# A change to a kernel

A Trainium2 kernel in raw Bass. Each change is traced through the code before it is run; then its result is given, and at the end why.

## The inputs

From the reference program:

~~~python
D_MODEL = 1024
BATCH = 1
SEQ = 512
DEPTH = 1
ATTN_HEAD_DIM = 64
ATTN_WIDTH = D_MODEL // 2
ATTN_HEADS = ATTN_WIDTH // ATTN_HEAD_DIM
GLA_HEADS = 4
GLA_VAL_WIDTH = D_MODEL // 2
GLA_KEY_WIDTH = GLA_VAL_WIDTH // 2
GLA_DK = GLA_KEY_WIDTH // GLA_HEADS
GLA_DV = GLA_VAL_WIDTH // GLA_HEADS
GLA_GATE_RANK = 16
GLA_TAU = 16.0
GLA_CHUNK = 64
MIX_WIDTH = ATTN_WIDTH + GLA_VAL_WIDTH
IN_SPLITS = (ATTN_WIDTH, ATTN_WIDTH, ATTN_WIDTH,
             GLA_KEY_WIDTH, GLA_KEY_WIDTH, GLA_VAL_WIDTH, GLA_VAL_WIDTH, 2 * GLA_GATE_RANK)
IN_WIDTH = sum(IN_SPLITS)
DILATED_BRANCHES = ((128, 1), (512, 4), (2048, 16))
HALF_SPAN = 64
T5_BUCKETS = 32
T5_MAX_DISTANCE = 1024
NEG_INF = -1e30
N_EXPERTS = 32
TOP_K = 4
D_FF = D_MODEL
SWIGLU_LIMIT = 7.0
SWIGLU_ALPHA = 1.702
MOE_BLOCK = 128
NORM_EPS = 1e-5
kernel_name = "hybrid_dilated_attn_gla_moe_encoder"
_drawn_inputs = setup_inputs
def setup_inputs(seed: int = 0) -> dict:
    key = jax.random.key(seed)
    ks = jax.random.split(key, 20)
    f32 = jnp.float32
    nrm = lambda k, shape, s: jax.random.normal(k, shape, f32) * s
    return {
        "x": nrm(ks[0], (BATCH, SEQ, D_MODEL), 1.0),
        "norm1_g": 1.0 + nrm(ks[1], (DEPTH, D_MODEL), 0.02),
        "w_in": nrm(ks[2], (DEPTH, D_MODEL, IN_WIDTH), D_MODEL ** -0.5),
        "rel_bias": nrm(ks[3], (T5_BUCKETS, ATTN_HEADS), 0.5),
        "gla_wg_fwd": nrm(ks[4], (DEPTH, GLA_GATE_RANK, GLA_KEY_WIDTH), GLA_GATE_RANK ** -0.5),
        "gla_bg_fwd": nrm(ks[5], (DEPTH, GLA_KEY_WIDTH), 0.1),
        "gla_wg_bwd": nrm(ks[6], (DEPTH, GLA_GATE_RANK, GLA_KEY_WIDTH), GLA_GATE_RANK ** -0.5),
        "gla_bg_bwd": nrm(ks[7], (DEPTH, GLA_KEY_WIDTH), 0.1),
        "gla_norm_g": 1.0 + nrm(ks[8], (DEPTH, GLA_VAL_WIDTH), 0.02),
        "w_out": nrm(ks[9], (DEPTH, MIX_WIDTH, D_MODEL), MIX_WIDTH ** -0.5),
        "norm2_g": 1.0 + nrm(ks[10], (DEPTH, D_MODEL), 0.02),
        "router_w": nrm(ks[11], (DEPTH, D_MODEL, N_EXPERTS), D_MODEL ** -0.5),
        "router_b": nrm(ks[12], (DEPTH, N_EXPERTS), 0.01),
        "moe_w1": nrm(ks[13], (DEPTH, N_EXPERTS, D_MODEL, 2 * D_FF), D_MODEL ** -0.5),
        "moe_b1": nrm(ks[14], (DEPTH, N_EXPERTS, 2 * D_FF), 0.01),
        "moe_w2": nrm(ks[15], (DEPTH, N_EXPERTS, D_FF, D_MODEL), D_FF ** -0.5),
        "moe_b2": nrm(ks[16], (DEPTH, N_EXPERTS, D_MODEL), 0.01),
        "final_g": 1.0 + nrm(ks[17], (D_MODEL,), 0.02),
    }
def setup_inputs(seed=0):
    import zlib
    import numpy as np
    out = dict(_drawn_inputs(seed))
    spreads = {}
    factors = {'moe_b1': 8.0, 'moe_b2': 8.0, 'final_g': 2.874}
    for name, (base, spread) in spreads.items():
        noise = np.random.default_rng([zlib.crc32(name.encode()), seed]).standard_normal(out[name].shape)
        drawn = base * np.exp(spread * noise) if base else spread * noise
        out[name] = __import__('jax').numpy.asarray(drawn.astype(out[name].dtype))
    for name, factor in factors.items():
        out[name] = (out[name] * factor).astype(out[name].dtype)
    return out
~~~

## The kernel

This version passes the check below. Parts that the changes do not touch are left out, as marked.

~~~python
from contextlib import ExitStack
import numpy as np
import concourse.bass as bass
from concourse import mybir
F32 = mybir.dt.float32
I32 = mybir.dt.int32
U32 = mybir.dt.uint32
ALU = mybir.AluOpType
ACT = mybir.ActivationFunctionType
AX = mybir.AxisListType
P = 128
D, SEQ = 1024, 512
NT, NK = SEQ // P, D // P
HA, DH = 8, 64
NP = HA // 2
HG, DK, DV = 4, 64, 128
CH = 64
NCH = SEQ // CH
# ... lines 19 to 22 left out
E, TOPK, FF = 32, 4, 1024
# ... lines 24 to 26 left out
GR = 32
NG = SLOTS // GR
NJ = P // GR
# ... lines 30 to 38 left out
CI, CU, CO, CIO = 0, 128, 256, 384
# ... lines 40 to 78 left out
def ds_halves(i):
    return (1, 0) if i < 2 else (0, 1)
def pre_jobs():
    jobs = [(("vec",), "v")]
    def turned_n(t):
        return [(("nT", t, q), "a" if t and q else "v") for q in range(2)]
    jobs += turned_n(0) + turned_n(1) + [(("rel", 0), "v"), (("rel", 1), "a")] + turned_n(2) + turned_n(3)
    jobs += [(("gqk", c), "a") for c in range(4)] + [(("gz",), "v")]
    jobs += [(("aq", c), "a") for c in range(4)] + [(("gate", i), "v") for i in range(4)]
    jobs += [(("ak", c), "a") for c in range(4)]
    def scores(i, t):
# ... lines 90 to 100 stand in the diff
        jobs += [(("at", t, par), "v") for par in range(2)] + [(("go", t), "v")]
        if t == 0:
            jobs += [(("pv", 1), "a")]
        jobs += scores(3, t) + [(("o", t, par), "a") for par in range(2)]
    jobs += turned(4, "avav") + turned(5, "avav") + turned(6, "avav") + [(("pv", 2), "a")]
    jobs += turned(7, "avav") + [(("pv", 3), "a")]
# ... lines 107 to 116 stand in the diff
        if t == NT - 1:
            late += [(("xT", t, 0), "a")]
# ... lines 119 to 128 stand in the diff
    ctx = ExitStack()
    def sem(name):
        return ctx.enter_context(nc.semaphore(name))
    SIZE = 53208
    RING = 40960
    mem = ctx.enter_context(nc.sbuf_tensor("mem", [P, SIZE], F32))
    def view(at, *shape, parts=P, dt=F32):
        n = int(np.prod(shape))
        assert at + n <= SIZE
        a = mem[0:parts, at:at + n]
        if dt is not F32:
            a = a.bitcast(dt)
        if len(shape) == 2:
            a = a.rearrange("p (a b) -> p a b", a=shape[0])
        if len(shape) == 3:
            a = a.rearrange("p (a b c) -> p a b c", a=shape[0], b=shape[1])
        if len(shape) == 4:
            a = a.rearrange("p (a b c d) -> p a b c d", a=shape[0], b=shape[1], c=shape[2])
        return a
# ... lines 148 to 152 left out
    win = {"gqk": view(wA, NK, 512), "av": view(wA, NK, 512), "aq": view(wB, NK, 512), "go": view(wB, NK, 512),
           "ak": view(wC, NK, 512), "gv": view(wD, NK, 512)}
    NTt = view(o_nt, NK, SEQ)
    XN = view(o_qk, NT, D)
    QK = view(o_qk, NK, SEQ)
    OS = [QK[:, s, :] for s in (0, 1, 2, 4)]
# ... lines 159 to 166 left out
    ST = view(o_ga, 4, NCH, DV)
    GV = view(o_gv, NT, 512)
# ... lines 169 to 175 left out
    def take(n):
        nonlocal at
        at += n
        return at - n
    RWs = view(take(NK * E), NK, E)
    G2 = view(take(D), D)
    RHS = [view(take(2 * TOPK * E), TOPK, E, 2) for _ in range(2)]
    ONS = [view(take(TOPK * SLOTS), TOPK, SLOTS) for _ in range(2)]
    OHT = [view(take(TOPK * E), TOPK, E) for _ in range(2)]
    LG = view(take(E), E)
    OHV = view(take(TOPK * E), TOPK, E)
    MSEL = view(take(NT * E), NT, E)
# ... lines 188 to 193 stand in the diff
    HB = view(o_l, NG, 2 * FF // NJ)
    SGM = view(o_l + 1536, NG, FF // NJ)
    ACTV = view(o_l + 2304, NG, FF // NJ)
    YB = view(o_l + 2304, NG, D // NJ)
    ATT = view(o_l + 3072, NG, NF, GR)
    o_t = RING + 4096
    TB = view(o_t, 4, TW)
# ... lines 201 to 203 left out
    HT = [view(o_t + NK * P * q, NK, P) for q in range(2)]
# ... lines 205 to 232 left out
    win["gz"] = view(o_gz, NK, 32)
# ... lines 234 to 237 left out
    CF = view(take(NCF), NCF)
# ... lines 239 to 244 left out
    st16 = view(take(16), NT, HG)
# ... lines 246 to 273 left out
    ident = CF[:, CI:CI + P]
# ... lines 275 to 284 left out
    jobs = pre_jobs()
    index = {name: j for j, (name, _, _) in enumerate(jobs)}
    emptied, before = [], []
    count, last = {"v": 0, "a": 0}, {}
    for j, (_, e, b) in enumerate(jobs):
        count[e] += 1
        emptied.append(count[e])
        before.append(last.get(b))
# ... lines 293 to 295 left out
    def bank_of(name):
        return bank[jobs[index[name]][2]]
    def wait_empty(eng, *names):
        most = {}
        for n in names:
            j = index[n]
            most[jobs[j][1]] = max(most.get(jobs[j][1], 0), emptied[j])
        for e, v in most.items():
            eng.wait_ge(bank_empty[e], v)
    def wait_full(eng, name):
        eng.wait_ge(bank_full, index[name] + 1)
# ... lines 307 to 309 left out
    s_win = {k: sem(f"win_{k}_loaded") for k in ("gqk", "gz", "gv", "go", "aq", "ak", "av")}
# ... lines 311 to 321 left out
    s_os = sem("gla_out_ready")
# ... lines 323 to 325 left out
    s_rwg = sem("router_scaled")
# ... lines 327 to 357 left out
    def _(sp):
        def load_x(t):
            sp.dma_start(X[:, t, :], x[t * P:(t + 1) * P, :]).then_inc(s_x[t], 16)
        wv = w_in.rearrange("(k p) n -> p k n", p=P)
        def load_win(name, off, w=512):
            sp.dma_start(win[name], wv[:, :, off:off + w]).then_inc(s_win[name], 16)
# ... lines 364 to 366 left out
        sp.dma_start(win["gqk"][:, 0:NK // 2, :], wv[:, 0:NK // 2, OFF_GQK:OFF_GQK + 512]).then_inc(s_win["gqk"], 16)
        sp.dma_start(win["gqk"][:, NK // 2:NK, :], wv[:, NK // 2:NK, OFF_GQK:OFF_GQK + 512]).then_inc(s_gqk2, 16)
# ... lines 369 to 381 left out
        sp.dma_start(RWs, router_w.rearrange("(k p) e -> p k e", p=P)).then_inc(s_rw, 16)
# ... lines 383 to 391 left out
        wait_full(sp, ("pv", NP - 1))
# ... lines 393 to 395 left out
        wait_full(sp, ("gT", HG - 1))
# ... lines 397 to 405 left out
        for t in range(NT):
            wait_full(sp, ("wo", t, 1))
# ... lines 408 to 414 left out
            sp.dma_start(rows[t], X[:, t, :]).then_inc(s_acc0, 16)
        static_w2(1, 0)
        wait_full(sp, ("x0", 1))
        wait_full(sp, ("tab",))
# ... lines 419 to 421 left out
        def load_w1(q, k, e):
            sp.dma_start(W1[q][:, 2 * k:2 * k + 2, :],
                         w1[bass.ds(e, 1), :, :].rearrange("e (p k) n -> (e p) k n", k=NK)[:, 2 * k:2 * k + 2, :]
                         ).then_inc(s_w1[q][k], 16)
        def load_w2(f, e):
            sp.dma_start(W2[:, 4 * f:4 * f + 4, :],
                         w2[bass.ds(e, 1), :, :].rearrange("e (p f) n -> (e p) f n", f=NF)[:, 4 * f:4 * f + 4, :]
                         ).then_inc(s_w2[f], 16)
        def reload(i, q, place):
            e1 = sp.value_load(EMAP[0:1, bass.ds(2 * i + (q + 1), 1)], min_val=0, max_val=E - 1)
            e2 = sp.value_load(EMAP[0:1, bass.ds(2 * i + (q + 2), 1)], min_val=0, max_val=E - 1)
# ... lines 433 to 452 left out
        e1 = sp.value_load(EMAP[0:1, bass.ds(2 * pairs + 1, 1)], min_val=0, max_val=E - 1)
# ... lines 454 to 464 left out
    def _(pe):
        done = [0]
        def begin(name):
            j = index[name]
            if before[j] is not None:
                wait_empty(pe, jobs[before[j]][0])
            return bank_of(name)
        def full(name, ins):
            assert index[name] == done[0], (name, jobs[done[0]])
            done[0] += 1
            ins.then_inc(bank_full, 1)
# ... lines 476 to 480 left out
        b = begin(("vec",))
        full(("vec",), pe.transpose(b[:, 0:NV], VRW, ident[0:NV, 0:NV]))
        def turned_n(t):
            pe.wait_ge(s_xn, t + 1)
            for q in range(2):
                b = begin(("nT", t, q))
                for c in range(4):
                    k = 4 * q + c
                    m = pe.transpose(b[:, c * P:(c + 1) * P], XN[:, t, k * P:(k + 1) * P], ident)
                full(("nT", t, q), m)
        def half_features(b, c, tokens):
            for k in range(NK):
                if k == NK // 2:
                    pe.wait_ge(s_gqk2, 16)
                m = pe.matmul(b[:, tokens], win["gqk"][:, k, c * P:(c + 1) * P], NTt[:, k, tokens],
                              start=k == 0, stop=k == NK - 1)
            return m
        def features(name, w, c):
            b = begin(name)
            for k in range(NK):
                m = pe.matmul(b[:, :], w[:, k, c * P:(c + 1) * P], NTt[:, k, :], start=k == 0, stop=k == NK - 1)
            full(name, m)
        def tokens(name, w, t):
            b = begin(name)
            for k in range(NK):
                m = pe.matmul(b[:, :], NTt[:, k, t * P:(t + 1) * P], w[:, k, :], start=k == 0, stop=k == NK - 1)
            full(name, m)
# ... lines 508 to 511 left out
        for i in range(2):
            b = begin(("rel", i))
            full(("rel", i), pe.matmul(b[0:HA, :], RX, OH[:, 512 * i:512 * (i + 1)], start=True, stop=True))
        pe.wait_ge(s_win["gqk"], 16)
        wait_empty(pe, *[("nT", t, q) for t in range(2) for q in range(2)])
        firsts = [begin(("gqk", c)) for c in range(2)]
# ... lines 518 to 521 left out
        firsts.append(begin(("gqk", 2)))
        half_features(firsts[2], 2, slice(0, 2 * P))
        wait_empty(pe, *[("nT", t, q) for t in range(2, NT) for q in range(2)])
        for c in range(3):
            full(("gqk", c), half_features(firsts[c], c, slice(2 * P, SEQ)))
        features(("gqk", 3), win["gqk"], 3)
        pe.wait_ge(s_win["gz"], 16)
        b = begin(("gz",))
        for h in range(2):
            for j in range(4):
                k = 4 * h + j
                m = pe.matmul(b[32 * j:32 * (j + 1), :], win["gz"][:, k, :], NTt[:, k, :], start=h == 0, stop=h == 1)
        full(("gz",), m)
        pe.wait_ge(s_win["aq"], 16)
        for c in range(4):
            features(("aq", c), win["aq"], c)
        wait_empty(pe, ("gz",))
        pe.wait_ge(s_wg, 16 * 8)
        for i in range(4):
            b = begin(("gate", i))
            full(("gate", i), pe.matmul(b[:, :], WGt[:, i // 2, (i % 2) * P:(i % 2 + 1) * P], ZT, start=True, stop=True))
        pe.wait_ge(s_win["ak"], 16)
        for c in range(4):
            features(("ak", c), win["ak"], c)
        def scores(i, t):
            if t == 0:
                wait_empty(pe, ("aq", i), ("ak", i))
            for hh in range(2):
                r = slice(DH * hh, DH * hh + DH)
                name = ("s", 2 * i + hh, t)
# ... lines 552 to 560 stand in the diff
            for t in range(NT):
                m = pe.transpose(b[:, t * P:(t + 1) * P], KS[:, i, t * P:(t + 1) * P], ident)
            full(("kst", i), m)
        def state_updates(i):
            wait_empty(pe, ("kst", i), *[("gv", t) for t in range(NT)])
            to = {par: begin(("ds", i, par)) for par in ds_halves(i)}
            m = {}
            for t in range(NT):
                for hh in range(2):
                    h = 2 * (i % 2) + hh
                    for par in ds_halves(i):
                        r = slice(CH * par, CH * par + CH)
                        m[par] = pe.matmul(to[par][DK * hh:DK * hh + DK, t * DV:(t + 1) * DV],
                                           KN[r, i, t, DK * hh:DK * hh + DK], GV[r, t, h * DV:(h + 1) * DV],
                                           start=True, stop=True)
# ... lines 576 to 585 stand in the diff
                b = begin(("pt", h, kb))
                for t in range(NT):
                    m = pe.transpose(b[:, t * P:(t + 1) * P], LP[h][:, t, kb * P:(kb + 1) * P], ident)
                full(("pt", h, kb), m)
        def values(i):
            wait_empty(pe, *[("pt", 2 * i + hh, kb) for hh in range(2) for kb in range(NT)],
                       *[("av", t) for t in range(NT)])
            b = begin(("pv", i))
            for kb in range(NT):
                for hh in range(2):
                    h = 2 * i + hh
                    m = pe.matmul(b[DH * hh:DH * hh + DH, :], AV[:, kb, h * DH:(h + 1) * DH], PT[h][:, kb, :],
                                  start=kb == 0, stop=kb == NT - 1)
            full(("pv", i), m)
        turned(0)
        turned(1)
        scores(2, 0)
        values(0)
        turned(2)
        scores(2, 1)
        turned(3)
        scores(2, 2)
        scores(2, 3)
        def chunk_scores(t):
            if t == 0:
                pe.wait_ge(s_k, 12)
            to = [begin(("at", t, par)) for par in range(2)]
            m = [None, None]
            for fc in range(2):
                for d in range(2):
                    i = 2 * d + fc
                    n = 2 * fc + d
                    for par in range(2):
                        r = slice(DK * par, DK * par + DK)
                        m[par] = pe.matmul(to[par][:, n * P:(n + 1) * P], KD[r, i, t * P:(t + 1) * P],
                                           QD[r, i, t * P:(t + 1) * P], start=True, stop=True)
            for par in range(2):
                full(("at", t, par), m[par])
        def gla_out(t):
            wait_empty(pe, *[("ds", i, par) for i in range(4) for par in range(2)])
            to = [begin(("o", t, par)) for par in range(2)]
            pe.wait_ge(s_abs, t + 1)
            for fc in range(2):
                for par in range(2):
                    h = 2 * fc + par
                    pe.matmul(to[par][:, fc * DV:(fc + 1) * DV], ABS[t % 2][:, par, fc, :],
                              GV[:, t, h * DV:(h + 1) * DV], start=fc == 0, stop=False, skip_group_check=True)
# ... lines 633 to 635 left out
            for fc in range(2):
                col = slice(fc * DV, (fc + 1) * DV)
                for q, (d, half) in enumerate(parts):
                    i, n = 2 * d + fc, 2 * t + half
                    for par in range(2):
                        r = slice(DK * par, DK * par + DK)
                        m[par] = pe.matmul(to[par][CH * half:CH * half + CH, col], QD[r, i, n * CH:(n + 1) * CH],
                                           ST[r, i, n, :], start=False, stop=q == len(parts) - 1, skip_group_check=True)
            for par in range(2):
                full(("o", t, par), m[par])
        pe.wait_ge(s_win["go"], 16)
        for t in range(NT):
            chunk_scores(t)
            tokens(("go", t), win["go"], t)
            if t == 0:
                values(1)
            scores(3, t)
            gla_out(t)
        turned(4)
        turned(5)
# ... lines 656 to 669 stand in the diff
                              start=k == 0, stop=k == NK - 1)
            return m
        def turned_x(t, q):
            wait_empty(pe, ("wo", t, q))
            b = begin(("xT", t, q))
            for c in range(4):
                k = 4 * q + c
                m = pe.transpose(b[:, c * P:(c + 1) * P], X[:, t, k * P:(k + 1) * P], ident)
            full(("xT", t, q), m)
        def logits(b, t, ks):
# ... lines 680 to 685 stand in the diff
            if t:
                pe.matmul(b[:, 0:E], ones, MSUM[t - 2] if t > 1 else MSEL[:, 0, :], start=True, stop=False)
            full(("rank", t), pe.matmul(b[:, 0:E], above, MSEL[:, t, :], start=t == 0, stop=True))
        def first_tokens(t, r):
            if t == 0 and r != 1:
                begin(("x0", r // 2))
            pe.wait_ge(s_oh0, t + 1)
            for j in range(NJ):
                m = pe.matmul(bank_of(("x0", r // 2))[GR * j:GR * (j + 1), (r % 2) * 256:(r % 2) * 256 + 256],
                              OH0[t][:, GR * r:GR * (r + 1)], X[:, t, 256 * j:256 * (j + 1)],
                              start=t == 0 and r != 1, stop=t == NT - 1, skip_group_check=True)
            return m
        tab = bank_of(("tab",))
        def table(t):
            if t == 0:
                begin(("tab",))
            pe.wait_ge(s_rhs, t + 1)
            for a in range(TOPK):
# ... lines 704 to 730 stand in the diff
                    mixed(b, t, 1, range(3, 4))
                    turned_x(t, 0)
                    mixed(b, t, 1, range(4, 6))
                else:
                    mixed(b, t, 1, range(3, 6))
                table(t - 1).then_inc(s_tabm, 1)
                m = mixed(b, t, 1, range(6, NK))
            full(("wo", t, 1), m)
        u = NT - 1
        b = begin(("lg", u))
        wait_empty(pe, ("xT", u, 0))
        logits(b, u, range(0, 4))
# ... lines 743 to 745 left out
        wait_empty(pe, ("xT", u, 1))
        full(("lg", u), logits(b, u, range(4, NK)))
# ... lines 748 to 754 left out
        for r in range(1, NG):
            full(("x0", r // 2), first_tokens(u, r))
        b = begin(("total",))
        pe.matmul(b[:, 0:E], ones, MSUM[u - 2], start=True, stop=False)
        full(("total",), pe.matmul(b[:, 0:E], ones, MSEL[:, u, :], start=False, stop=True))
        def spread():
            b = begin(("rep",))
            wait_empty(pe, ("tab",))
# ... lines 763 to 765 left out
            full(("rep",), m)
# ... lines 767 to 779 left out
        def also():
            return pe.matmul(bank[7][:, 0:4], ident, ident[:, 0:4], start=True, stop=True, skip_group_check=True)
        def first_parts():
            pe.wait_ge(s_w1[0][0], 16)
            for r in range(NG):
# ... lines 785 to 787 left out
                if r == 1:
                    full(("tab",), table(u))
# ... lines 790 to 797 left out
            assert done[0] == len(jobs)
# ... lines 799 to 846 left out
        for j in range(NJ):
            if j:
                pe.wait_ge(s_yb, 2 * NG * pairs + (NG + j))
            pe.matmul(bank[LAST[0][j]][:, 0:D // NJ], ident, XF[:, 0, j * (D // NJ):(j + 1) * (D // NJ)],
# ... lines 851 to 866 left out
    def _(pool):
# ... lines 868 to 880 left out
        pool.memset(MSK[:, 0, bass.ds(0, NCH, CH)], 0.0).then_inc(s_ms, 1)
        pool.memset(MSK[:, 1, bass.ds(CH - 1, NCH, CH)], 0.0).then_inc(s_ms, 1)
# ... lines 883 to 916 left out
        def normed(t):
            for n in range(2):
                half = slice(n * 512, (n + 1) * 512)
                wait_empty(pool, ("wo", t, n))
                pool.tensor_tensor(HN[t % 2][:, half], X[:, t, half], G2[:, half], ALU.mult).then_inc(s_hx, 1)
# ... lines 922 to 954 left out
        with pool.Fori(0, 2 * pairs + 1) as g:
            column = pool.value_load(CMAP[0:1, bass.ds(g, 1)], min_val=0, max_val=COLS - 1)
            pool.tensor_copy(GTC, TAB[:, :, bass.ds(column, 1), 1:2].rearrange("p a b c -> p (a b c)")).then_inc(s_gc, 1)
            rows_of(SI, bass.ds(column, 1)).then_inc(s_si, 1)
            column = pool.value_load(CMAP[0:1, bass.ds(g + 2, 1)], min_val=0, max_val=COLS - 1)
            pool.wait_ge(s_xt, NG * g + 2 * NG)
            gather(bass.ds(column, 1), g + 3)
# ... lines 962 to 969 left out
        column = pool.value_load(CMAP[0:1, bass.ds(2 * pairs + 1, 1)], min_val=0, max_val=COLS - 1)
        pool.tensor_copy(GTC, TAB[:, :, bass.ds(column, 1), 1:2].rearrange("p a b c -> p (a b c)")).then_inc(s_gc, 1)
        pool.tensor_copy(VL, TABI[:, :, bass.ds(column, 1), 0:1].rearrange("p a b c -> p (a b c)")).then_inc(s_vl, 1)
# ... lines 973 to 977 left out
    def _(act):
        def emptied_by(ins):
            ins.then_inc(bank_empty["a"], 1)
        def plain(name, dst, scale=1.0):
            wait_full(act, name)
            emptied_by(act.activation(dst, bank_of(name)[:, :], ACT.Copy, scale=scale))
        def by_tiles(name, k, scale=1.0):
            wait_full(act, name)
            emptied_by(act.activation(MIX[:, k // 4, :, k % 4, :], bank_of(name)[:, :].rearrange("p (t b) -> p t b", t=NT), ACT.Copy,
# ... lines 987 to 993 left out
        act.dma_start(ident, const_f[:, 0:P]).then_inc(s_ident, 16)
# ... lines 995 to 998 left out
        def squared_x(t):
            act.wait_ge(s_x[t], 16)
            act.activation(JUNK, X[:, t, :], ACT.Square, accum_out=st4[:, t:t + 1]).then_inc(s_sq, 1)
            mean_root(t, t + 1)
        def turned_n(t):
            wait_empty(act, ("vec",))
            wait_full(act, ("nT", t, 1))
            for c in range(4):
                k = 4 + c
                ins = act.activation(NTt[:, k, t * P:(t + 1) * P], bank_of(("nT", t, 1))[:, c * P:(c + 1) * P], ACT.Copy,
                                     scale=VT[:, V1 + k:V1 + k + 1])
            emptied_by(ins)
# ... lines 1011 to 1014 left out
        emptied_by(act.activation(RELF[:, 512:1024], bank_of(("rel", 1))[0:HA, :], ACT.Copy))
# ... lines 1016 to 1021 left out
        def gq_or_gk(c):
            plain(("gqk", c), (GQ if c < 2 else GK)[:, c % 2, :], 0.125 if c < 2 else 1.0)
# ... lines 1024 to 1031 left out
        for c in range(4):
            plain(("aq", c), QK[:, c, :], 0.125)
# ... lines 1034 to 1041 left out
        def decays(i):
# ... lines 1043 to 1048 left out
            act.activation(EG[:, i, :], gB[:, i, bass.ds(first, NCH, CH)], ACT.Exp, scale=1.0 / TAU).then_inc(s_ex, 1)
        plain(("ak", 0), QK[:, 4, :])
        decays(0)
        decays(1)
        plain(("ak", 1), QK[:, 5, :])
        decays(2)
        decays(3)
        plain(("ak", 2), QK[:, 6, :])
        plain(("ak", 3), QK[:, 7, :])
        def probs(i, t):
            act.wait_ge(s_neg, NT * i + t + 1)
# ... lines 1060 to 1068 stand in the diff
        for i in range(4):
            wait_full(act, ("kst", i))
            emptied_by(act.activation(KN[:, i, :, :], bank_of(("kst", i))[:, :].rearrange("p (a b) -> p a b", b=P), ACT.Copy))
        act.wait_ge(s_b, 4)
        for t in range(NT):
            probs(1, t)
            plain(("av", t), AV[:, t, :])
        for h in (6, 7):
            bias_rows(h)
        def turned(h, kbs):
            for kb in kbs:
                plain(("pt", h, kb), PT[h][:, kb, :])
        turned(0, range(1, NT))
        turned(1, range(1, NT))
# ... lines 1083 to 1090 stand in the diff
            wait_full(act, ("go", t))
            act.activation(GO[:, t, :], bank_of(("go", t))[:, :], ACT.Sigmoid).then_inc(s_sig0, 1)
            if t == 0:
                by_tiles(("pv", 1), 1)
            probs(3, t)
            for par in range(2):
                wait_full(act, ("o", t, par))
                emptied_by(act.activation(OS[t].rearrange("p (f q e) -> p q f e", f=2, q=2)[:, par, :, :],
# ... lines 1099 to 1106 stand in the diff
        for h in range(HG):
            by_tiles(("gT", h), 4 + h, VT[:, VG + h:VG + h + 1])
        def squares(t, n):
            wait_empty(act, ("wo", t, n))
            act.wait_ge(s_sq, NT + 2 * t + n)
            act.activation(JUNK2, X[:, t, n * 512:(n + 1) * 512], ACT.Square,
                           accum_out=ssq[:, t, n:n + 1]).then_inc(s_sq, 1)
        def turned_x(t):
            wait_full(act, ("xT", t, 0))
            emptied_by(act.activation(HT[t % 2][:, 0:4, :], bank_of(("xT", t, 0))[:, :].rearrange("p (a b) -> p a b", b=P),
                                      ACT.Copy))
        def top_exp(t):
            act.wait_ge(s_exg, t + 1)
            act.activation(GT[:, t, :], GT[:, t, :], ACT.Exp, accum_out=g4[:, t:t + 1]).then_inc(s_exr, 1)
# ... lines 1121 to 1126 stand in the diff
            if t == NT - 1:
                turned_x(t)
                act.activation(DUM[:, 0:1], DUM[:, 1:2], ACT.Sqrt)
            squares(t, 1)
            root(2 + t, st4[:, t:t + 1], EPSt)
            act.wait_ge(s_hx, 2 * t + 2)
            act.wait_ge(s_rs, t + 1)
            act.activation(HN[t % 2], HN[t % 2], ACT.Copy, scale=st4[:, t:t + 1]).then_inc(s_hn, 1)
# ... lines 1135 to 1140 left out
        with act.Fori(0, 2 * pairs + 2) as g:
            following = act.value_load(EMAP[0:1, bass.ds(g + 1, 1)], min_val=0, max_val=E - 1)
            act.wait_ge(s_b1p, g + 1)
            act.dma_start(B1Q[::GR, :], b1[bass.ds(following, 1), :].rearrange("e (j n) -> (e j) n", j=NJ)).then_inc(s_b1, 16)
            act.wait_ge(s_b2p, g + 1)
            act.dma_start(B2Q[::GR, :], b2[bass.ds(following, 1), :].rearrange("e (j n) -> (e j) n", j=NJ)).then_inc(s_b2, 16)
# ... lines 1147 to 1150 left out
            for r in range(NG):
                act.wait_ge(s_yb, NG * g + r + 1)
                act.activation(YN[:, r, :], YB[:, r, :], ACT.Copy, scale=GTC[:, r:r + 1]).then_inc(s_yn, 1)
# ... lines 1154 to 1162 left out
    def _(v):
# ... lines 1164 to 1168 left out
        def emptied_by(ins):
            ins.then_inc(bank_empty["v"], 1)
# ... lines 1171 to 1174 left out
        def normalized(t):
            v.wait_ge(s_sd, t + 1)
            link(v.reciprocal(st4[:, t:t + 1], st4[:, t:t + 1]))
            v.tensor_scalar(XN[:, t, :], X[:, t, :], st4[:, t:t + 1], None, ALU.mult).then_inc(s_xn, 1)
        def turned_n(t, q):
            wait_full(v, ("nT", t, q))
            emptied_by(v.tensor_tensor(NTt[:, 4 * q:4 * q + 4, t * P:(t + 1) * P],
                                       bank_of(("nT", t, q))[:, :].rearrange("p (a b) -> p a b", b=P),
# ... lines 1183 to 1186 left out
        emptied_by(v.tensor_copy(VT, bank_of(("vec",))[:, 0:NV]))
# ... lines 1188 to 1192 left out
        emptied_by(v.tensor_copy(RELF[:, 0:512], bank_of(("rel", 0))[0:HA, :]))
# ... lines 1194 to 1198 left out
        emptied_by(v.tensor_copy(ZT, bank_of(("gz",))[:, :]))
        for i in range(4):
            wait_full(v, ("gate", i))
            emptied_by(v.tensor_scalar(gA[:, i, :], bank_of(("gate", i))[:, :], VT[:, VB + i:VB + i + 1], None, ALU.add))
        def decay_sums(i):
# ... lines 1204 to 1209 left out
            v.tensor_tensor(chunks(KS[:, i, :]), bcast(gB[:, i, bass.ds(first, NCH, CH)], CH), chunks(gB[:, i, :]),
# ... lines 1211 to 1226 left out
        def logits(i, t):
            for h in (2 * i, 2 * i + 1):
                if t == 0:
                    v.wait_ge(s_tb[h % 4], 16 * (h // 4 + 1))
                wait_full(v, ("s", h, t))
                emptied_by(v.tensor_tensor_reduce(
                    out=LP[h][:, t, :], in0=bank_of(("s", h, t))[:, :],
                    in1=TB[:, h % 4, t * P:t * P + SEQ][:, ::-1], scale=1.0, scalar=-3.0e38,
                    op0=ALU.add, op1=ALU.max, accum_out=mx4[:, h % 4, t:t + 1]))
            wait_empty(v, ("s", 2 * i + 1, t))
            pair = slice(2 * (i % 2), 2 * (i % 2) + 2)
            v.tensor_scalar(mx4[:, pair, t], mx4[:, pair, t], -1.0, None, ALU.mult).then_inc(s_neg, 1)
        def normalize(i, t):
            pair = slice(2 * (i % 2), 2 * (i % 2) + 2)
            v.wait_ge(s_p, 2 * (NT * i + t) + 2)
            v.reciprocal(rden[:, pair, t], den4[:, pair, t]).then_inc(s_rd, 1)
            v.wait_ge(s_rd, NT * i + t + 1)
            for h in (2 * i, 2 * i + 1):
                v.tensor_scalar(LP[h][:, t, :], LP[h][:, t, :], rden[:, h % 4, t:t + 1], None, ALU.mult).then_inc(s_pn, 1)
        def states(i):
            back = i >= 2
            wait_full(v, ("ds", i, ds_halves(i)[1]))
            if i == 0:
                v.wait_ge(s_ex, 16)
            order = range(NCH - 1, 0, -1) if back else range(NCH - 1)
            for q, n in enumerate(order):
                add = bank_of(("ds", i, n % 2))[:, (n // 2) * DV:(n // 2 + 1) * DV]
                to = n - 1 if back else n + 1
                if q == 0:
                    ins = v.tensor_copy(ST[:, i, to, :], add)
                else:
                    ins = v.scalar_tensor_tensor(ST[:, i, to, :], ST[:, i, n, :], EG[:, i, n:n + 1], add,
                                                 ALU.mult, ALU.add)
                if q < NCH - 3:
                    link(ins)
                else:
                    emptied_by(ins)
                    wait_empty(v, ("ds", i, n % 2))
        def turned(h, *kbs):
            for kb in kbs:
                wait_full(v, ("pt", h, kb))
                emptied_by(v.tensor_copy(PT[h][:, kb, :], bank_of(("pt", h, kb))[:, :]))
        for t in range(NT):
            logits(0, t)
# ... lines 1271 to 1281 stand in the diff
        turned(2, 0)
# ... lines 1283 to 1292 stand in the diff
                wait_full(v, ("at", t, par))
                if t >= 2:
                    v.wait_ge(s_abs, t - 1)
                for fc in range(2):
                    ins = v.copy_predicated(
                        AB[:, 2 * (t % 2) + par, fc * 256:(fc + 1) * 256].rearrange("p (d c) -> p d c", d=2), mask,
                        bank_of(("at", t, par))[:, fc * 256:(fc + 1) * 256].rearrange("p (d c) -> p d c", d=2))
                    if fc == 0:
                        link(ins)
                emptied_by(ins)
        def gla_squares(t):
            wait_empty(v, ("o", t, 1))
            link(v.tensor_tensor(SQT, OS[t], OS[t], ALU.mult))
            link(v.tensor_reduce(st16[:, t, :], SQT.rearrange("p (h e) -> p h e", h=HG), AX.X, ALU.add))
        v.wait_ge(s_zero, 1)
        v.wait_ge(s_const, 32)
        for t in range(NT):
            masked(t)
            normalize(*((3, t - 1) if t else (2, NT - 1)))
            wait_full(v, ("go", t))
            v.wait_ge(s_sig0, t + 1)
            emptied_by(v.tensor_tensor(GO[:, t, :], GO[:, t, :], bank_of(("go", t))[:, :], ALU.mult))
            logits(3, t)
            if t:
                gla_squares(t - 1)
        def gated(t):
            o3 = OS[t].rearrange("p (h e) -> p h e", h=HG)
            link(v.tensor_tensor(o3, o3, bcast(st16[:, t, :], DV), ALU.mult))
            v.tensor_tensor(OS[t], OS[t], GO[:, t, :], ALU.mult).then_inc(s_os, 1)
        normalize(3, NT - 1)
        turned(4, 1, 3)
        gla_squares(NT - 1)
        v.tensor_scalar(st16, st16, 1.0 / DV, EPS, ALU.mult, ALU.add).then_inc(s_var, 1)
        turned(5, 1, 3)
        wait_empty(v, ("go", NT - 1))
        turned(6, 1, 3)
        v.wait_ge(s_sd, NT + 1)
        link(v.reciprocal(st16, st16))
        gated(0)
        gated(1)
        turned(7, 1, 3)
        gated(2)
# ... lines 1335 to 1340 stand in the diff
        v.tensor_copy(CMAP[:, 0:4], CF[0:1, CIO:CIO + 4]).then_inc(ch_v, 1)
        v.tensor_copy(CJI, CF[:, CJ:CJ + 1]).then_inc(ch_v, 1)
        chain[0] += 3
        def added(t, n):
            wait_full(v, ("wo", t, n))
            emptied_by(v.tensor_tensor(X[:, t, n * 512:(n + 1) * 512], bank_of(("wo", t, n))[:, :],
                                       X[:, t, n * 512:(n + 1) * 512], ALU.add))
# ... lines 1348 to 1353 left out
        def turned_x(t):
            wait_full(v, ("xT", t, 1))
            emptied_by(v.tensor_copy(HT[t % 2][:, 4:8, :], bank_of(("xT", t, 1))[:, :].rearrange("p (a b) -> p a b", b=P)))
        def top4(t):
            wait_full(v, ("lg", t))
            v.wait_ge(s_rs, t + 1)
            emptied_by(v.scalar_tensor_tensor(LG, bank_of(("lg", t))[:, 0:E], st4[:, t:t + 1], RB,
                                              ALU.mult, ALU.add))
            wait_empty(v, ("lg", t))
# ... lines 1363 to 1367 left out
            v.tensor_reduce(MSEL[:, t, :], OHT[t % 2].rearrange("p k e -> p e k"), AX.X, ALU.add).then_inc(s_dt, 1)
# ... lines 1369 to 1372 left out
        def first_slots(t):
            wait_full(v, ("rank", t))
            link(v.scalar_tensor_tensor(RK, bank_of(("rank", t))[:, 0:1], 1.0, MSEL[:, t, 0:1], ALU.add, ALU.mult))
            v.tensor_scalar(OH0[t], CF[:, CSN:CSN + SLOTS], RK, st4[:, t:t + 1],
                            ALU.is_equal, ALU.mult).then_inc(s_oh0, 1)
        def slotted(t):
            emptied_by(v.tensor_tensor(OHV, OHT[t % 2],
                                       bank_of(("rank", t))[:, 0:E].unsqueeze(1).to_broadcast([P, TOPK, E]), ALU.mult))
            wait_empty(v, ("rank", t))
            link(v.tensor_reduce(RA[:, TOPK * t:TOPK * (t + 1)], OHV, AX.X, ALU.add))
# ... lines 1383 to 1389 left out
        def overflowing(t):
# ... lines 1391 to 1397 left out
            link(v.tensor_reduce(OV, OVC, AX.X, ALU.add))
# ... lines 1399 to 1428 left out
        wait_full(v, ("x0", 0))
        emptied_by(v.tensor_tensor(XG[:, 0:2, :], bank_of(("x0", 0))[:, :].rearrange("p (r n) -> p r n", r=2),
                                   G2Q.unsqueeze(1).to_broadcast([P, 2, D // NJ]), ALU.mult))
        wait_empty(v, ("x0", 0))
        token_turned(0)
        token_turned(1)
        wait_full(v, ("x0", 1))
        emptied_by(v.tensor_tensor(XG[:, 2, :], bank_of(("x0", 1))[:, 0:D // NJ], G2Q, ALU.mult))
        wait_empty(v, ("x0", 1))
# ... lines 1438 to 1440 left out
        wait_full(v, ("total",))
        v.tensor_scalar(MANY, bank_of(("total",))[0:GR, 4:E], float(2 * GR), None, ALU.is_gt).then_inc(ch_v, 1)
        chain[0] += 1
        emptied_by(v.tensor_tensor(CMP, bcast(bank_of(("total",))[:, 0:E], THR), thr.to_broadcast([P, E, THR]), ALU.is_gt))
# ... lines 1445 to 1449 left out
        def wide(a, n):
# ... lines 1451 to 1453 left out
        wait_empty(v, ("total",))
        linked(v.tensor_reduce(NB, CMP, AX.X, ALU.add),
# ... lines 1456 to 1460 left out
        linked(v.tensor_reduce(PN, PAIR, AX.X, ALU.add))
        v.tensor_scalar(PAIRS[:, N_FULL:N_FULL + 1], FULL[0:1, :], PN[0:1, 0:1], 2.0, ALU.add, ALU.add).then_inc(s_emap, 1)
        wait_full(v, ("tab",))
        emptied_by(v.tensor_copy(T96, bank_of(("tab",))[0:SLOTS, 0:2 * E]))
# ... lines 1465 to 1473 left out
        wait_full(v, ("rep",))
# ... lines 1475 to 1577 left out
        def total(t):
            v.wait_ge(s_yl[t], 16)
            v.wait_ge(s_add, t + 1)
            if t == NT - 1:
                whole = XF[:, t, :].rearrange("p (j n) -> p j n", j=NJ)
                ins = v.tensor_tensor(whole, whole, WIDE, ALU.add)
            else:
                for j in range(NJ):
                    part = XF[:, t, j * (D // NJ):(j + 1) * (D // NJ)]
                    ins = v.tensor_tensor(part, part, bank[LAST[t][j]][:, 0:D // NJ], ALU.add)
# ... lines 1588 to 1596 left out
def kernel(**inputs):
# ... lines 1598 to 1612 left out
    args = [nc.dram_tensor(f"in_{n}", v.shape, mybir.dt.from_np(v.dtype), kind="ExternalInput").ap()
            for n, v in arrays.items()]
    args.append(nc.dram_tensor("out_y", (SEQ, D), F32, kind="ExternalOutput").ap())
# ... lines 1616 to 1618 left out
~~~

## The check

Each version is built for the chip and then run in the instruction-level simulator with its race detector on. The run must end, and the outputs must be finite and agree with the reference within bounds. A version can fail by a data race, a semaphore race, a deadlock, NaN or inf, wrong values, a read of memory that it has not written, or a refusal by the build. The simulator fills memory that was never written with NaN and refuses most reads of bytes that still belong to an earlier tile.

## Change 1, to the kernel above

~~~diff
--- before.py
+++ after.py
@@ -90,11 +90,13 @@
         return [(("s", 2 * i + hh, t), "v") for hh in range(2)]
     def turned(h, engines):
         return [(("pt", h, kb), engines[kb]) for kb in range(NT)]
-    for t in range(NT):
-        jobs += scores(0, t) + [(("gv", t), "a")]
+    for t in range(0, NT, 2):
+        jobs += scores(0, t) + scores(0, t + 1) + [(("gv", t), "a"), (("gv", t + 1), "a")]
     jobs += [(("kst", i), "a") for i in range(4)]
-    for t in range(NT):
-        jobs += scores(1, t) + [(("av", t), "a")] + [(("ds", t, par), "v") for par in ds_halves(t)]
+    for t in range(0, NT, 2):
+        jobs += scores(1, t) + scores(1, t + 1)
+        for n in (t, t + 1):
+            jobs += [(("av", n), "a")] + [(("ds", n, par), "v") for par in ds_halves(n)]
     jobs += turned(0, "vaaa") + turned(1, "vaaa") + scores(2, 0) + [(("pv", 0), "a")]
     jobs += turned(2, "vaaa") + scores(2, 1) + turned(3, "vaaa") + scores(2, 2) + scores(2, 3)
     for t in range(NT):
@@ -107,10 +109,11 @@
     jobs += [(("gT", h), "a") for h in range(HG)]
     jobs = [(name, e, j % 8) for j, (name, e) in enumerate(jobs)]
     ring = 0
+    order = (4, 5, 6, 0, 1, 2, 3)
     late = []
     for t in range(NT):
         if t:
-            late += [(("xT", t - 1, 0), "a"), (("xT", t - 1, 1), "v"), (("lg", t - 1), "v")]
+            late += [(("xT", t - 1, 0), "a"), (("xT", t - 1, 1), "v"), (("lgp", t - 1), "a"), (("lg", t - 1), "v")]
         late += [(("wo", t, 0), "v")]
         if t:
             late += [(("rank", t - 1), "v")]
@@ -119,10 +122,10 @@
         late += [(("wo", t, 1), "v")]
     late += [(("xT", NT - 1, 1), "v"), (("lg", NT - 1), "v"), (("rank", NT - 1), "v")]
     for name, e in late:
-        jobs.append((name, e, ring % 7))
+        jobs.append((name, e, order[ring % 7]))
         ring += 1
-    jobs += [(name, "v", (ring + n) % 7) for n, name in enumerate((("x0", 0), ("x0", 1), ("total",)))]
-    jobs += [(("tab",), "v", 7), (("rep",), "v", (ring + 3) % 7)]
+    jobs += [(name, "v", order[(ring + n) % 7]) for n, name in enumerate((("x0", 0), ("x0", 1), ("total",)))]
+    jobs += [(("tab",), "v", 7), (("rep",), "v", order[(ring + 3) % 7])]
     return jobs
 def encoder_block(nc, x, norm1_g, norm2_g, bg_f, bg_b, gla_g, w_in, rel_bias, wg_f, wg_b, w_out, router_w, router_b,
                   w1, b1, w2, b2, final_g, const_f, const_late, const_i, const_rel, out):
@@ -188,6 +191,7 @@
     MSUM = [view(take(E), E) for _ in range(2)]
     JUNK2 = view(take(512), 512)
     FST, RK = view(take(TOPK), TOPK), view(take(1), 1)
+    STACK, LGT = view(take(E), E), view(take(P), P)
     assert at <= o_ks, at
     X = view(RING, NT, D)
     o_l = RING
@@ -552,9 +556,11 @@
                 b = begin(name)
                 full(name, pe.matmul(b[:, :], QK[r, i, t * P:(t + 1) * P], QK[r, NP + i, :], start=True, stop=True))
         pe.wait_ge(s_win["gv"], 16)
-        for t in range(NT):
+        for t in range(0, NT, 2):
             scores(0, t)
+            scores(0, t + 1)
             tokens(("gv", t), win["gv"], t)
+            tokens(("gv", t + 1), win["gv"], t + 1)
         for i in range(4):
             pe.wait_ge(s_k, 3 * i + 1)
             b = begin(("kst", i))
@@ -576,10 +582,12 @@
             for par in ds_halves(i):
                 full(("ds", i, par), m[par])
         pe.wait_ge(s_win["av"], 16)
-        for t in range(NT):
+        for t in range(0, NT, 2):
             scores(1, t)
-            tokens(("av", t), win["av"], t)
-            state_updates(t)
+            scores(1, t + 1)
+            for n in (t, t + 1):
+                tokens(("av", n), win["av"], n)
+                state_updates(n)
         def turned(h):
             pe.wait_ge(s_pn, 2 * NT * (h // 2 + 1))
             for kb in range(NT):
@@ -656,14 +664,6 @@
         turned(6)
         values(2)
         turned(7)
-        values(3)
-        for h in range(HG):
-            b = begin(("gT", h))
-            for t in range(NT):
-                if h == 0:
-                    pe.wait_ge(s_os, t + 1)
-                m = pe.transpose(b[:, t * P:(t + 1) * P], OS[t][:, h * DV:(h + 1) * DV], ident)
-            full(("gT", h), m)
         def mixed(b, t, n, ks):
             for k in ks:
                 m = pe.matmul(b[:, :], MIX[:, k // 4, t, k % 4, :], WO[:, k, n * 512:(n + 1) * 512],
@@ -680,6 +680,12 @@
             for k in ks:
                 m = pe.matmul(b[:, 0:E], HT[t % 2][:, k, :], RWs[:, k, :], start=k == 0, stop=k == NK - 1)
             return m
+        def logit_parts(t):
+            b = begin(("lgp", t))
+            for k in range(NK):
+                j = k % NJ
+                m = pe.matmul(b[GR * j:GR * (j + 1), 0:P], RWs[:, k, :], HT[t % 2][:, k, :], start=k < NJ, stop=k >= NJ)
+            full(("lgp", t), m)
         def ranks(t):
             pe.wait_ge(s_dt, t + 1)
             b = begin(("rank", t))
@@ -704,27 +710,44 @@
                 m = pe.matmul(tab[0:SLOTS, 0:2 * E], ONS[t % 2][:, a, :], RHS[t % 2][:, a, :, :],
                               start=t == 0 and a == 0, stop=t == NT - 1 and a == TOPK - 1)
             return m
-        wait_empty(pe, *[("pv", i) for i in range(NP)], *[("gT", h) for h in range(HG)])
         pe.wait_ge(s_wo, 16)
-        for t in range(NT):
+        wait_empty(pe, ("pv", 0), ("pv", 1))
+        wide = [begin(("wo", 0, n)) for n in range(2)]
+        mixed(wide[0], 0, 0, range(0, 2))
+        values(3)
+        wait_empty(pe, ("pv", 2))
+        mixed(wide[0], 0, 0, range(2, 3))
+        for h in range(HG):
+            b = begin(("gT", h))
+            for t in range(NT):
+                if h == 0:
+                    pe.wait_ge(s_os, t + 1)
+                m = pe.transpose(b[:, t * P:(t + 1) * P], OS[t][:, h * DV:(h + 1) * DV], ident)
+            full(("gT", h), m)
+        wait_empty(pe, ("pv", 3))
+        mixed(wide[0], 0, 0, range(3, 4))
+        mixed(wide[1], 0, 1, range(0, 4))
+        wait_empty(pe, *[("gT", h) for h in range(HG)])
+        full(("wo", 0, 0), mixed(wide[0], 0, 0, range(4, NK)))
+        full(("wo", 0, 1), mixed(wide[1], 0, 1, range(4, NK)))
+        for t in range(1, NT):
             b = begin(("wo", t, 0))
-            if t == 0:
-                m = mixed(b, t, 0, range(NK))
-            else:
+            if t:
                 mixed(b, t, 0, range(0, 2))
                 turned_x(t - 1, 0)
                 turned_x(t - 1, 1)
-                mixed(b, t, 0, range(2, 5))
+                mixed(b, t, 0, range(2, 4))
                 wait_empty(pe, ("xT", t - 1, 0), ("xT", t - 1, 1))
                 if t == 1:
-                    pe.wait_ge(s_rwg, 1)
-                full(("lg", t - 1), logits(begin(("lg", t - 1)), t - 1, range(NK)))
-                m = mixed(b, t, 0, range(5, NK))
+                    pe.wait_ge(s_rwg, 2)
+                logit_parts(t - 1)
+                mixed(b, t, 0, range(4, 6))
+                wait_empty(pe, ("lgp", t - 1))
+                full(("lg", t - 1), pe.matmul(begin(("lg", t - 1))[:, 0:E], LGT, STACK, start=True, stop=True))
+                m = mixed(b, t, 0, range(6, NK))
             full(("wo", t, 0), m)
             b = begin(("wo", t, 1))
-            if t == 0:
-                m = mixed(b, t, 1, range(NK))
-            else:
+            if t:
                 mixed(b, t, 1, range(0, 3))
                 ranks(t - 1)
                 if t == NT - 1:
@@ -1060,9 +1083,11 @@
             for h in (2 * i, 2 * i + 1):
                 act.activation(LP[h][:, t, :], LP[h][:, t, :], ACT.Exp, bias=mx4[:, h % 4, t:t + 1],
                                accum_out=den4[:, h % 4, t:t + 1]).then_inc(s_p, 1)
-        for t in range(NT):
-            probs(0, t)
-            plain(("gv", t), GV[:, t, :])
+        for t in range(0, NT, 2):
+            for n in (t, t + 1):
+                probs(0, n)
+            for n in (t, t + 1):
+                plain(("gv", n), GV[:, n, :])
         for h in (4, 5):
             bias_rows(h)
         act.wait_ge(s_k, 12)
@@ -1083,8 +1108,8 @@
         by_tiles(("pv", 0), 0)
         probs(2, 0)
         turned(2, range(1, NT))
+        turned(3, range(1, NT))
         probs(2, 1)
-        turned(3, range(1, NT))
         probs(2, 2)
         probs(2, 3)
         for t in range(NT):
@@ -1099,8 +1124,8 @@
                                           bank_of(("o", t, par))[:, 0:256].rearrange("p (f e) -> p f e", f=2), ACT.Copy))
         turned(4, (0, 2))
         turned(5, (0, 2))
+        turned(6, (0, 2))
         root(1, st16)
-        turned(6, (0, 2))
         by_tiles(("pv", 2), 2)
         turned(7, (0, 2))
         by_tiles(("pv", 3), 3)
@@ -1121,6 +1146,8 @@
         for t in range(NT):
             if t:
                 turned_x(t - 1)
+                wait_full(act, ("lgp", t - 1))
+                emptied_by(act.activation(LGT, bank_of(("lgp", t - 1))[:, 0:P], ACT.Copy))
             squares(t, 0)
             if t:
                 top_exp(t - 1)
@@ -1271,11 +1298,17 @@
             if t:
                 normalize(0, t - 1)
         normalize(0, NT - 1)
-        for t in range(NT):
+        for t in range(0, NT, 2):
             logits(1, t)
+            logits(1, t + 1)
+            normalize(1, t)
             states(t)
-            normalize(1, t)
+            if t == 0:
+                normalize(1, t + 1)
+                states(t + 1)
+        states(NT - 1)
         turned(0, 0)
+        normalize(1, NT - 1)
         turned(1, 0)
         wait_full(v, ("pv", 0))
         logits(2, 0)
@@ -1283,10 +1316,10 @@
         normalize(2, 0)
         logits(2, 1)
         turned(3, 0)
+        logits(2, 2)
         normalize(2, 1)
-        logits(2, 2)
+        logits(2, 3)
         normalize(2, 2)
-        logits(2, 3)
         mask = CIt[:, 0:2 * P].rearrange("p (d c) -> p d c", d=2)
         def masked(t):
             for par in range(2):
@@ -1335,6 +1368,7 @@
         gated(3)
         v.wait_ge(s_rw, 48)
         v.tensor_tensor(RWs, RWs, bcast(VT[:, V2:V2 + NK], E), ALU.mult).then_inc(s_rwg, 1)
+        v.tensor_reduce(STACK, ident.rearrange("p (j e) -> p e j", j=NJ), AX.X, ALU.add).then_inc(s_rwg, 1)
         io = CF[:, CIO:CIO + E]
         after_slots = CF[:, CSN:CSN + SLOTS].unsqueeze(1).to_broadcast([P, TOPK, SLOTS])
         v.tensor_copy(EMAP[:, 0:4], CF[0:1, CIO:CIO + 4]).then_inc(ch_v, 1)
~~~

### Trace

1. Hunks in order.
 - `pre_jobs`: scores(0) and scores(1) are paired. Late jobs gain `("lgp", t-1)` and a bank `order = (4,5,6,0,1,2,3)`.
 - SBUF: `STACK` (32 words) and `LGT` (128 words).
 - PE: gv and av loops paired; `logit_parts` added; `values(3)` and the gT transposes moved between pieces of `mixed` for t=0; logits for t<3 come from `lgp` and a fold matmul.
 - Scalar: probs(0) and gv paired, `turned(3)` before `probs(2, 1)`, `turned(6)` before `root(1)`, and an LGT copy.
 - Vector: logits, normalize and states reordered; `STACK` reduce, with `s_rwg` now reaching 2.

2. Job indices. vec 0, nT/rel to 10, gqk 11-14, gz 15, aq 16-19, gate 20-23, ak 24-27. Then s(0,0) 28-29, s(0,1) 30-31, gv0 32, gv1 33, second half 34-39, kst 40-43. Then s(1,0) 44-45, s(1,1) 46-47, av0 48, ds0 49-50, av1 51, ds1 52-53, s 54-57, av2 58, ds2 59-60, av3 61, ds3 62-63. Turned 0 and 1 take 64-71, s(2,0) 72-73, pv0 74, turned 2 75-78, s(2,1) 79-80, turned 3 81-84, s 85-88. The GLA loop holds 29 jobs to 117, turned 4-6 118-129, pv2 130, turned 7 131-134, pv3 135, gT 136-139.

3. Does PE keep that order for the assertion in `full`? gv: scores 0, scores 1, gv0, gv1. av: two scores, then av and ds for each n. Late: pv3, gT0-3, wo00, wo01, with `begin` of wo and the first `mixed` pieces of wo00 issued early. For t=1: xT, xT, lgp, lg, wo10, rank0, wo11. All agree.

4. Emptying counts need each engine to empty in list order.
 - Vector: s10, s11, states 0, states 1, s12, s13, states 2, states 3, pt00, pt10, s20, pt20, s21, pt30, s22, s23. That is the list. Inside `states` the forward order ends n=5 (half 1) then n=6 (half 0), as `ds_halves` gives (1, 0); backward ends n=2, n=1, giving (0, 1).
 - Scalar: gv0..3, kst, av, pt0, pt1, pv0, pt2, pt3, pv1, o, pt4, pt5, pt6, pv2, pt7, pv3, gT, then xT, lgp alternating and xT30. It matches.

5. Could the early `wide` banks collide with open jobs? wo00 takes bank 4, whose last user is 132 (pt 7,1), and wo01 bank 5, last user 133. pv3 is 135%8=7 and gT 0-3. The open groups share no bank with them, and `begin` waits for 132 and 133.

6. Late ring, banks: wo00 4, wo01 5, xT00 6, xT01 0, lgp0 1, lg0 2, wo10 3, rank0 4, wo11 5. Repeating to t=3: wo30 3, rank2 4, xT30 5, wo31 6, xT31 0, lg3 1, rank3 2. The ring ends at 27, so x0 gets order[6]=3 and order[0]=4, total 5, rep 6. Before, ring 24 gave 3, 4, 5, 6 too. Code with fixed banks after this point sees the same assignment. `begin` of wo10 precedes xT00, but its predecessor is gT3, already issued; wo31's is xT20, issued in trip 3. No wait points at later PE work.

7. Deadlock in the attention part? Vector `normalize(1, 0)` needs probs(1,0), which needs only s_neg 5. `normalize(1, 1)` needs av0 copied first; PE issues av0 after s(1,1). PE's s(1,3) needs bank 0 from av0 and bank 1 from ds(0,1), freed by states(0). `states(3)` needs ds3 banks 62 and 63, freed by logits(1,2). `normalize(1, 3)` now follows pt(0,0); probs(1,3) does not depend on it. s_pn reaches 16 before PE's turned(2), and vector reaches there without needing it.

8. `turned(3)` before `probs(2, 1)`: pt(3,·) needs banks of 73, 74, 75, 76, freed by logits(2,0), pv0, pt20 and pt21. Vector's `turned(3, 0)` precedes `normalize(2, 1)`. s(2,3) needs 79 and 80, emptied in logits(2,1). It flows.

9. `turned(6)` before `root(1)`: pt(6,·) uses predecessors 118-121, emptied without the root. Vector waits for the root only after its own `turned(6, 1, 3)`. PE's bank 4 begin needs pt71, after `gated(1)`, which root now precedes. No cycle.

10. MIX reads. Removed: one wait on all pv and gT. New: pv0, pv1 before k 0-1; pv2 before k 2; pv3 before k 3; all gT before k 4-7. `wide[1]` starts after pv3. Each slice has its wait. `s_os` is still waited in the h==0 transposes.

11. `pe.wait_ge(s_wo, 16)` now stands before `values(3)`. Could the WO load sit behind `wait_full(sp, ("pv", NP - 1))`? That would be a cycle. The load line and WO's place are left out, so it cannot be settled; no printed line shows that dependence.

12. Logit arithmetic. `logit_parts` writes [32j:32j+32, 0:128] with K=128, M=32, N=128; k=j starts and k=j+4 ends each group. Do the starts clear each other? The Trainium skill's PSUM page says that `first_mm` clears only the quadrants written, so four quadrants are independent, as in gz. `STACK[p, e]` sums ident[p, 32j+e] over j: 1 where p%32==e. `LGT` as lhsT gives [tokens, 32] summed over the four j: the full logits.

13. Orders for the new buffers. LGT for t is written after lgp(t) is full, and lg(t-1), its previous reader, stands before lgp(t) on PE, where the skill's TensorE page states matmuls complete in program order. lg waits for lgp emptied. STACK: both `s_rwg` increments come from vector, PE waits 2. PE transposes used ident long before, so vector's read follows its load through bank_full. The HT reads of `logit_parts` follow both xT emptyings.

14. Memory. The tiles are SBUF fp32 and legal for each engine. 160 more words fall under `assert at <= o_ks`; the start of the region and earlier tenants are left out, so neither sum nor alias can be formed. STACK is written after `gated(3)`, so after every GLA output was copied out, which leaves ST and GV dead.

15. Reused statistics: mx4 pair 0-1 is rewritten by logits(2,·) after normalize(0,·) saw those probs. s_rd and s_neg keep rising in (i, t) order. LP[4] still waits for pv0 full.

16. Weighing: all printed orders, banks and counts close. The riskiest new access is PE's early MIX and WO read; MIX is closed by `wait_empty(pe, ("pv", 0), ("pv", 1))` and its followers, while the `s_wo` position and the 160 words rest on unseen lines. A pass is forecast.

Verdict before the run: it passes the check (chance of passing: 79 in 100).

### Result

The version passed the check. It also gave the right result on a Trainium2 chip.

## Why change 1 passed

A near version deadlocked:

~~~text
DeadlockException: Deadlock detected!
simulate(): machine quiescent with 20 timeline(s) still parked — deadlock:
  core 0 I-1467: parked on SemWait { wait: SyncWait { sync_type: semaphore, id: 102, ant_name: Some("bank_empty_a"), wait_mode: sem_ge_imm, wait_value: Some(61), wait_reg: None }, receive_overhead_ns: 12 }
  core 0 I-3123: parked on SemWait { wait: SyncWait { sync_type: semaphore, id: 101, ant_name: Some("bank_empty_v"), wait_mode: sem_ge_imm, wait_value: Some(77), wait_reg: None }, receive_overhead_ns: 35 }
[cut]
~~~

From that version to this one:

~~~diff
--- before.py
+++ after.py
@@ -110,4 +110,5 @@
     jobs = [(name, e, j % 8) for j, (name, e) in enumerate(jobs)]
     ring = 0
+    order = (4, 5, 6, 0, 1, 2, 3)
     late = []
     for t in range(NT):
@@ -122,8 +123,8 @@
     late += [(("xT", NT - 1, 1), "v"), (("lg", NT - 1), "v"), (("rank", NT - 1), "v")]
     for name, e in late:
-        jobs.append((name, e, ring % 7))
+        jobs.append((name, e, order[ring % 7]))
         ring += 1
-    jobs += [(name, "v", (ring + n) % 7) for n, name in enumerate((("x0", 0), ("x0", 1), ("total",)))]
-    jobs += [(("tab",), "v", 7), (("rep",), "v", (ring + 3) % 7)]
+    jobs += [(name, "v", order[(ring + n) % 7]) for n, name in enumerate((("x0", 0), ("x0", 1), ("total",)))]
+    jobs += [(("tab",), "v", 7), (("rep",), "v", order[(ring + 3) % 7])]
     return jobs
 def encoder_block(nc, x, norm1_g, norm2_g, bg_f, bg_b, gla_g, w_in, rel_bias, wg_f, wg_b, w_out, router_w, router_b,
~~~

The riskiest edit is `wide = [begin(("wo", 0, n)) for n in range(2)]`, which now stands before `values(3)` and the gT transposes. `begin` waits until the bank's previous job is emptied, so that job must already be issued on PE.

The gT jobs have indices 136 to 139, banks 0 to 3. With `order = (4, 5, 6, 0, 1, 2, 3)`, wo(0,0) and wo(0,1) take banks 4 and 5. Their previous jobs are 132 and 133, pt(7,1) and pt(7,2), issued by `turned(7)` before `wide`. Vector and scalar can empty those without later PE work.

The near version used `ring % 7`, so wo(0,0) took bank 0, whose previous job is gT0. Scalar-emptied jobs through pv3 number 60, so gT0 is the 61st: exactly the `bank_empty_a` value 61 in the message. PE would issue gT0 only after that wait. Of the 136 jobs before gT0, 76 are vector's, so wo(0,0) is the 77th: `bank_empty_v` 77 is a reader of its sum, likely pool's `normed`; scalar's `squares` cannot be reached, since scalar must first copy out pv3 and the gT banks, which PE has not issued. The rule comes from the code's `begin` and `before`. The kernel before the change also used `ring % 7`, but began wo(0,0) after every gT was issued and emptied.

The trace in hindsight. The forecast was right. Step 5 decided it: banks 4 and 5 with predecessors 132 and 133, against gT on 0 to 3. It framed this mainly as a collision, but its last sentence names the wait of `begin`, and step 9 follows pt(7,1) to its emptying. Step 11 rested on left-out lines about the WO load: the run shows that `pe.wait_ge(s_wo, 16)` closes no cycle there. Step 14 left the room and aliasing of the 160 new words open; the build and the passing check settle that they fit and break nothing in that run. The final step names the MIX read as riskiest, though the near version failed at the early `begin`.

To carry over. When a PSUM job is begun earlier than its place in the bank list, compute which job last held that bank and check that its instructions are already issued on the same engine before the wait.
